# A change to a kernel

A Trainium2 kernel in Tile for eight cores. Each change is traced through the code before it is run; then its result is given, and at the end why.

## The inputs

From the reference program:

~~~python
D_MODEL = 1024
BATCH = 1
SEQ = 1024
DEPTH = 1
CHUNK = 128
SG_HEADS = 8
SG_WIDTH = D_MODEL
SG_HEAD_DIM = SG_WIDTH // SG_HEADS
CV_WIDTH = D_MODEL
CV_K = 31
FFN_DIM = 2816
FFN_K = 3
EPS = 1e-6
IN_COLS = 2 * SG_WIDTH + 2 * CV_WIDTH + 2 * D_MODEL
kernel_name = "hybrid_gmlp_conformer_convffn_encoder"
_drawn_inputs = setup_float32
def setup_float32(seed: int = 0) -> dict:
    key = jax.random.key(0)
    ks = jax.random.split(key, 20)
    f32 = jnp.float32
    L, D = DEPTH, D_MODEL
    def nrm(k, shape, scale):
        return jax.random.normal(k, shape, f32) * scale
    return {
        "x": jax.random.normal(ks[0], (BATCH, SEQ, D), f32),
        "norm1_g": 1.0 + nrm(ks[1], (L, D), 0.02),
        "w_in": nrm(ks[2], (L, D, IN_COLS), D ** -0.5),
        "sg_ln_g": 1.0 + nrm(ks[3], (L, SG_WIDTH), 0.02),
        "sg_ln_b": nrm(ks[4], (L, SG_WIDTH), 0.02),
        "sg_w": nrm(ks[5], (L, SG_HEADS, CHUNK, CHUNK), CHUNK ** -0.5),
        "sg_b": 1.0 + nrm(ks[6], (L, SG_HEADS, CHUNK), 0.1),
        "w_a_out": nrm(ks[7], (L, SG_WIDTH, D), SG_WIDTH ** -0.5),
        "cv_dw_w": nrm(ks[8], (L, CV_K, CV_WIDTH), CV_K ** -0.5),
        "cv_dw_b": nrm(ks[9], (L, CV_WIDTH), 0.02),
        "cv_ln_g": 1.0 + nrm(ks[10], (L, CV_WIDTH), 0.02),
        "cv_ln_b": nrm(ks[11], (L, CV_WIDTH), 0.02),
        "w_b_out": nrm(ks[12], (L, CV_WIDTH, D), CV_WIDTH ** -0.5),
        "w_o": nrm(ks[13], (L, D, D), D ** -0.5),
        "norm2_g": 1.0 + nrm(ks[14], (L, D), 0.02),
        "w_up": nrm(ks[15], (L, D, 2 * FFN_DIM), D ** -0.5),
        "ffn_dw_w": nrm(ks[16], (L, FFN_K, FFN_DIM), FFN_K ** -0.5),
        "ffn_dw_b": nrm(ks[17], (L, FFN_DIM), 0.02),
        "w_down": nrm(ks[18], (L, FFN_DIM, D), FFN_DIM ** -0.5),
        "final_g": 1.0 + nrm(ks[19], (D,), 0.02),
    }
def setup_float32(seed=0):
    import zlib
    import numpy as np
    out = dict(_drawn_inputs(seed))
    spreads = {}
    factors = {'norm1_g': 3.482,
     'sg_ln_g': 8.0,
     'sg_ln_b': 8.0,
     'cv_dw_b': 18.937,
     'cv_ln_g': 62.352,
     'cv_ln_b': 64.0,
     'norm2_g': 12.288,
     'ffn_dw_b': 16.894,
     'final_g': 8.047,
     'sg_b': 3.819}
    for name, (base, spread) in spreads.items():
        noise = np.random.default_rng([zlib.crc32(name.encode()), seed]).standard_normal(out[name].shape)
        drawn = base * np.exp(spread * noise) if base else spread * noise
        out[name] = __import__('jax').numpy.asarray(drawn.astype(out[name].dtype))
    for name, factor in factors.items():
        out[name] = (out[name] * factor).astype(out[name].dtype)
    return out
def setup_inputs():
    return {k: jnp.asarray(v).astype(jnp.bfloat16) for k, v in setup_float32(0).items()}
~~~

## The kernel

This version passes the check below.

~~~python
from contextlib import ExitStack
import concourse.bass as bass
import concourse.tile as tile
from concourse import mybir
from concourse.masks import make_identity
from concourse.replica_groups import get_cc_xor_peer_info
BF = mybir.dt.bfloat16
F32 = mybir.dt.float32
ACT = mybir.ActivationFunctionType
OP = mybir.AluOpType
ALL = ("core_a", "core_b", "hbm")
GROUPS = [list(range(8))]
P = 128
EPS = 1e-6
MB = [128, 128, 96]
def input_shard_spec():
    return {
        "cv_dw_w": (None, None, ALL),
        "cv_dw_b": (None, ALL),
        "ffn_dw_w": (None, None, ALL),
        "ffn_dw_b": (None, ALL),
        "x": (None, ALL, None),
        "w_down": (None, None, ("core_a", "core_b")),
        "final_g": (("core_a", "core_b"),),
    }
def kernel(tc: tile.TileContext, ins: dict, outs: list) -> None:
    nc = tc.nc
    out = outs[0]
    V, A, G, PE, SP = nc.vector, nc.scalar, nc.gpsimd, nc.tensor, nc.sync
    pid = SP.partition_id()
    with ExitStack() as ctx:
        sb = ctx.enter_context(tc.sbuf_pool(name="sb", bufs=1))
        ov = ctx.enter_context(tc.sbuf_pool(name="ov", bufs=1))
        rot = ctx.enter_context(tc.sbuf_pool(name="rot", bufs=2))
        ps = ctx.enter_context(tc.psum_pool(name="ps", bufs=6))
        pst = ctx.enter_context(tc.psum_pool(name="pst", bufs=2))
        ET = mybir.EngineType
        ctx.enter_context(tc.manual_schedule(engines={ET.PE, ET.Activation, ET.DVE, ET.SP, ET.Pool}))
        def after(dma, ins):
            tc.add_manual_dep(
                dma.ins,
                ins.ins.name,
                mybir.DependencyInfo(mybir.DependencyClass.Sync, mybir.DependencyReason.DATA),
                reason="pace",
            )
        def T(shape, dt, name):
            return sb.tile(list(shape), dt, name=name)
        def O(shape, dt, name, kb):
            return ov.tile(list(shape), dt, name=name, offset=int(kb * 1024))
        def MM(shape=(P, 512)):
            return ps.tile(list(shape), F32, tag="mm", name="mm")
        def TP():
            return pst.tile([P, 4, P], BF, tag="tp", name="tp")
        nrecv = T([P, 8, 1024], BF, "nrecv")
        uvrecv = T([P, 8, 256], BF, "uvrecv")
        grecv = T([P, 8, 256], BF, "grecv")
        crecv = T([P, 8, P], BF, "crecv")
        srecv = T([P, 8, 2], F32, "srecv")
        Rb = T([P, 8, P + 1], BF, "Rb")
        arecv = {(b, t): T([P, 8, P], BF, f"arecv{b}{t}") for b in range(3) for t in range(4)}
        res = T([P, 4, 257], F32, "res")
        wa, wb, wo = (T([P, 8, 1024], BF, n) for n in ("wa", "wb", "wo"))
        land = [w[:, :, c : c + 260] for w in (wa, wb) for c in (0, 512)]
        recvs = [t[:] for t in (nrecv, uvrecv, grecv, crecv, srecv, Rb, res, *arecv.values())] + land
        w_in = ins["w_in"]
        xo = T([P, 1024], BF, "xo")
        g1r = T([8, P], BF, "g1r")
        A.dma_start(out=xo[:, 0:512], in_=ins["x"][0, :, 0:512])
        A.dma_start(out=g1r[:], in_=ins["norm1_g"][0].rearrange("(k p) -> k p", p=P))
        SP.dma_start(out=xo[:, 512:1024], in_=ins["x"][0, :, 512:1024])
        win_ag = O([P, 8, 2, P], BF, "win_ag", 0)
        win_uv = O([P, 8, 256], BF, "win_uv", 4)
        win_gg = O([P, 8, 256], BF, "win_gg", 8)
        def wslice(c0, n, k0, k1):
            return w_in[0, k0 * P : k1 * P, bass.ds(pid * n + c0, n)].rearrange("(k p) c -> p k c", p=P)
        def load_ag(k0):
            ds = []
            for gi, c0 in ((1, 3072), (0, 2048)):
                ds.append(SP.dma_start(out=win_ag[:, k0 : k0 + 2, gi, :], in_=wslice(c0, 128, k0, k0 + 2)))
            return ds[0]
        load_ag(0)
        load_ag(2)
        taps = T([32, P], BF, "taps")
        G.memset(taps[:], 0.0)
        warm = T([P, 512], BF, "warm")
        V.memset(warm[:], 0.0)
        wact = T([P, 1], F32, "wact")
        V.memset(wact[:], 0.0)
        A.activation(wact[:], wact[:], ACT.Sqrt)
        ident = T([P, P], BF, "ident")
        make_identity(nc, ident[:])
        mhalf = T([P, 1], F32, "mhalf")
        G.memset(mhalf[:], -0.5)
        epst = T([P, 1], F32, "epst")
        G.memset(epst[:], EPS)
        ones = T([P, P], BF, "ones")
        G.memset(ones[:], 1.0)
        hT = O([P, 1056], BF, "hT", 26.5)
        G.memset(hT[:, 0:15], 0.0)
        G.memset(hT[:, 1039:1056], 0.0)
        def warmup(n, cols=512):
            pm = MM()
            for _ in range(n):
                PE.matmul(pm[:, 0:cols], warm[:, 0:P], warm[:, 0:cols], start=True, stop=True)
        PIECES = [(k, k + 1) for k in range(8)]
        nsems = len(PIECES) + 1 + 5 + 1 + 3 + 5 + 1 + 4
        with tc.collective(replica_groups=GROUPS, shared_outs=recvs, sems=nsems) as cc:
            sems = list(cc.sems)
            def send(dst, src, **kw):
                s = sems.pop()
                n = cc.remote_dma_broadcast_einops(dst, src, remote_sem=s, **kw)
                cc.wait_inc(s, n, acquire=[dst])
            def a2a(dst, src):
                send(dst, src, rearrange="R p S f -> S p R f")
            def ag(dst, src):
                send(dst, src, repeat="R p f -> S p R f")
            def rstd(ssq, n):
                t = rot.tile([P, 1], F32, name="rs_t")
                if n == 2:
                    G.tensor_scalar(t[:], ssq[:, 0:1], ssq[:, 1:2], EPS, OP.add, OP.add)
                else:
                    G.tensor_scalar(t[:], ssq[:, 0:1], EPS, None, OP.add)
                r = rot.tile([P, 1], F32, name="rs_r")
                G.tensor_tensor(r[:], t[:], mhalf[:], OP.pow)
                return r
            def sumsq(src, dst):
                junk = rot.tile([P, 512], BF, name="junk")
                j = junk[:] if len(src.shape) == 2 else junk[:].rearrange("p (q c) -> p q c", q=src.shape[1])
                A.activation(j, src, ACT.Square, scale=1.0 / 32, accum_out=dst)
            nsend = T([P, 8, P], BF, "nsend")
            nfl = nsend[:].rearrange("p a b -> p (a b)")
            def transposes(src, h):
                tp = TP()
                for k in range(4):
                    PE.transpose(tp[:, k, :], src[:, (h * 4 + k) * P : (h * 4 + k + 1) * P], ident[:])
                return tp
            def send_T(src, g, k0, k1):
                tp = TP()
                for k in range(k0, k1):
                    PE.transpose(tp[:, k - k0, :], src[:, k * P : (k + 1) * P], ident[:])
                return send_piece(tp, g, k0, k1)
            def send_piece(tp, g, k0, k1):
                e = V.tensor_tensor(
                    nsend[:, k0:k1, :],
                    tp[:, 0 : k1 - k0, :],
                    g[:, k0:k1].unsqueeze(2).to_broadcast([P, k1 - k0, P]),
                    OP.mult,
                )
                sl = slice(k0 * P, k1 * P)
                ag(nrecv[:, :, sl], nfl[:, sl])
                return e
            def row_of(r):
                dg = rot.tile([P, P], BF, name="dg", bufs=1)
                V.tensor_scalar(dg[:], ident[:], r[:], None, OP.mult)
                rs = rot.tile([P, P + 1], BF, name="rs_row", bufs=1)
                V.tensor_copy(rs[:, P : P + 1], r[:])
                pr = pst.tile([P, P], F32, tag="tp", name="pr")
                PE.matmul(pr[:], ones[:], dg[:], start=True, stop=True)
                rows.append(V.tensor_copy(rs[:, 0:P], pr[:]))
                return rs[:]
            rows = []
            def by4(v):
                return v.rearrange("p (r t) -> p r t", r=4)
            nr = nrecv[:].rearrange("p r (k t) -> p r k t", k=8)
            warmup(4)
            warmup(1, 256)
            pg = pst.tile([P, 8], BF, tag="tp", name="pg")
            PE.transpose(pg[:], g1r[:], ident[0:8, 0:8])
            g1 = T([P, 8], F32, "g1")
            V.tensor_copy(g1[:], pg[:])
            ss1 = T([P, 2], F32, "ss1")
            for i in range(2):
                sumsq(xo[:, i * 512 : (i + 1) * 512], ss1[:, i : i + 1])
            r1 = T([P, 1], F32, "r1")
            for k0, k1 in PIECES:
                e = send_T(xo, g1, k0, k1)
                if k0 < 7:
                    warmup(1, 192)
                if k0 == 2:
                    after(load_ag(4), e)
                if k0 == 5:
                    after(load_ag(6), e)
            A.dma_start(out=taps[0:31, :], in_=ins["cv_dw_w"][0])
            cvb = T([P, 1], BF, "cvb")
            A.dma_start(out=cvb[:], in_=ins["cv_dw_b"].rearrange("o c -> c o"))
            V.tensor_tensor(r1[:], ss1[:, 0:1], ss1[:, 1:2], OP.add)
            A.activation(r1[:], r1[:], ACT.Sqrt, bias=epst[:])
            A.activation(wact[:], mhalf[:], ACT.Gelu_apprx_tanh)
            V.reciprocal(r1[:], r1[:])
            wsc = MM((P, 4, 8))
            for b in range(4):
                for j in range(4):
                    PE.matmul(
                        wsc[32 * j : 32 * j + 32, b, :],
                        taps[:, 32 * b : 32 * b + 32],
                        ident[0:32, 8 * j : 8 * j + 8],
                        start=True,
                        stop=True,
                        tile_position=(0, 32 * j),
                    )
            e4 = T([P, 32], BF, "e4")
            for j in range(4):
                G.tensor_copy(e4[32 * j : 32 * j + 32, :], ident[32 * j : 32 * j + 32, 32 * j : 32 * j + 32])
            warmup(1, 128)
            agmm = []
            acc = {(gi, t): MM() for t in range(2) for gi in (1, 0)}
            for k in range(8):
                for (gi, t), pm in acc.items():
                    m = PE.matmul(
                        pm[:].rearrange("p (r t) -> p r t", r=4),
                        win_ag[:, k, gi, :],
                        nr[:, t * 4 : (t + 1) * 4, k, :],
                        start=(k == 0),
                        stop=(k == 7),
                    )
                    agmm.append(m)
                if k == 1:
                    ag(Rb[:], row_of(r1))
            cw = T([P, 32, 32], BF, "cw")
            V.scalar_tensor_tensor(
                cw[:],
                e4[:].unsqueeze(1).to_broadcast([P, 32, 32]),
                0.5,
                wsc[:].rearrange("p b i -> p (b i)").unsqueeze(2).to_broadcast([P, 32, 32]),
                OP.mult,
                OP.mult,
            )
            for k0 in (0, 4):
                d = SP.dma_start(out=win_uv[:, k0 : k0 + 4, :], in_=wslice(0, 256, k0, k0 + 4))
                if k0 == 0:
                    after(d, rows[-1])
            for k0 in (0, 4):
                d = SP.dma_start(out=win_gg[:, k0 : k0 + 4, :], in_=wslice(4096, 256, k0, k0 + 4))
            sgw = O([P, 8, P], BF, "sgw", 20.5)
            SP.dma_start(out=sgw[:], in_=ins["sg_w"][0].rearrange("h i j -> i h j"))
            def load_rows(w, name):
                v = ins[name][0].rearrange("(r p) c -> p r c", p=P)
                first = None
                for r in range(8):
                    for i in range(2):
                        sl = slice(i * 512, (i + 1) * 512)
                        d = SP.dma_start(out=w[:, r, sl], in_=v[:, r, sl])
                        first = first or d
                return first
            X = O([P, 4, 1032], BF, "X", 12)
            def times_r1(gi, t):
                d = rot.tile([P, 512], BF, name=f"ag{gi}")
                V.tensor_tensor(by4(d[:]), by4(acc[gi, t][:]), Rb[:, 4 * t : 4 * t + 4, 0:P], OP.mult)
                return d
            R1f, R1h = T([P, 8, 1], F32, "R1f"), T([P, 8, 1], F32, "R1h")
            V.tensor_copy(R1f[:], Rb[:, :, P : P + 1])
            V.tensor_scalar(R1h[:], Rb[:, :, P : P + 1], 0.5, None, OP.mult)
            gr = [times_r1(1, 0), times_r1(1, 1)]
            tgs = []
            for t in range(2):
                tgs.append(rot.tile([P, 512], BF, name="tg"))
                A.activation(tgs[t][:], gr[t][:], ACT.Tanh, scale=0.5)
            ar = [times_r1(0, 0), times_r1(0, 1)]
            for t in range(2):
                V.scalar_tensor_tensor(
                    hT[:, 15 + t * 512 : 15 + (t + 1) * 512], tgs[t][:], 1.0, ar[t][:], OP.add, OP.mult
                )
            for j in range(4):
                for b in range(4):
                    (SP if b % 2 else G).dma_start(
                        out=X[32 * j : 32 * j + 32, b, 0:1031],
                        in_=hT[32 * b : 32 * b + 32, 8 * j : 8 * j + 1031],
                    )
            sgb = T([P, 8], BF, "sgb")
            SP.dma_start(out=sgb[:], in_=ins["sg_b"][0].rearrange("h i -> i h"))
            gB, bB = O([P, 1024], BF, "gB", 22.5), O([P, 1024], BF, "bB", 24.5)
            SP.dma_start(out=gB[:], in_=ins["sg_ln_g"].broadcast_to([P, 1024]))
            SP.dma_start(out=bB[:], in_=ins["sg_ln_b"].broadcast_to([P, 1024]))
            cg, cb, g2 = (T([P, 8], BF, n) for n in ("cg", "cb", "g2"))
            for t, n in ((cg, "cv_ln_g"), (cb, "cv_ln_b"), (g2, "norm2_g")):
                SP.dma_start(out=t[:], in_=ins[n][0].rearrange("(k p) -> p k", p=P))
            load_rows(wa, "w_a_out")
            load_rows(wb, "w_b_out")
            load_rows(wo, "w_o")
            wup = T([P, 8, 704], BF, "wup")
            for k0 in range(0, 8, 2):
                for i in range(2):
                    SP.dma_start(
                        out=wup[:, k0 : k0 + 2, i * 352 : (i + 1) * 352],
                        in_=ins["w_up"][0, k0 * P : (k0 + 2) * P, bass.ds(pid * 352 + i * 2816, 352)].rearrange(
                            "(k p) c -> p k c", p=P
                        ),
                    )
            fw, fb = T([P, 3, 3], BF, "fw"), T([P, 3], BF, "fb")
            G.memset(fw[:, 2, :], 0.0)
            G.memset(fb[:, 2:3], 0.0)
            for b in range(3):
                m = MB[b]
                SP.dma_start(out=fw[:m, b, :], in_=ins["ffn_dw_w"][0, :, b * P : b * P + m].rearrange("k c -> c k"))
                SP.dma_start(out=fb[:m, b : b + 1], in_=ins["ffn_dw_b"][:, b * P : b * P + m].rearrange("o c -> c o"))
            fg = T([P, 256], BF, "fg")
            SP.dma_start(out=fg[:], in_=ins["final_g"][:].unsqueeze(0).broadcast_to([P, 256]))
            wd = [T([P, 8, 256], BF, "wd0"), T([P, 8, 256], BF, "wd1"), None]
            wdv = ins["w_down"][0].rearrange("(r f) c -> f r c", r=8)
            def load_wd(b):
                ds = []
                for r in range(0, 8, 4):
                    ds.append(SP.dma_start(out=wd[b][: MB[b], r : r + 4, :], in_=wdv[b * P : b * P + MB[b], r : r + 4, :]))
                if b == 2:
                    for i in range(2):
                        SP.dma_start(
                            out=wd[2][96:128, 3 * i : 3 * i + 3, :],
                            in_=wdv[2 * P : 2 * P + 96, 6 + i, :].rearrange("(j p) d -> p j d", p=32),
                        )
                return ds[0]
            def natural(w, c, mid=None):
                pm = MM((P, 256))
                for k in range(8):
                    if mid and k == 4:
                        mid()
                    PE.matmul(pm[:], nr[:, c, k, :], w[:, k, :], start=(k == 0), stop=(k == 7))
                return pm
            uvsend = O([P, 8, 256], BF, "uvsend", 30.75)
            uv01 = [MM((P, 256)) for _ in range(2)]
            for k0 in (0, 4):
                for c in range(2):
                    for k in range(k0, k0 + 4):
                        PE.matmul(uv01[c][:], nr[:, c, k, :], win_uv[:, k, :], start=(k == 0), stop=(k == 7))
            for c in range(8):
                pm = uv01[c] if c < 2 else natural(win_uv, c)
                A.activation(uvsend[:, c, :], pm[:], ACT.Gelu_apprx_tanh, scale=R1f[:, c, :])
            a2a(uvrecv[:], uvsend[:])
            wsT = O([P, 8, P], BF, "wsT", 28.75)
            for h in range(2):
                tp = TP()
                for k in range(4):
                    PE.transpose(tp[:, k, :], sgw[:, h * 4 + k, :], ident[:])
                V.tensor_copy(wsT[:, h * 4 : h * 4 + 4, :], tp[:])
            csend, csq = T([P, 8, P], BF, "csend"), T([P, 8, P], BF, "csq")
            for t in range(2):
                pc = MM()
                for i in range(8):
                    for b in range(4):
                        PE.matmul(
                            pc[32 * b : 32 * b + 32, :],
                            cw[:, b * 8 + i, :],
                            X[:, b, i + t * 512 : i + t * 512 + 512],
                            start=(i == 0),
                            stop=(i == 7),
                            tile_position=(0, 32 * b),
                        )
                sl = slice(t * 4, t * 4 + 4)
                pv = pc[:].rearrange("p (s t) -> p s t", s=4)
                A.activation(csend[:, sl, :], pv, ACT.Identity, bias=cvb[:, 0:1])
                V.tensor_tensor(csq[:, sl, :], csend[:, sl, :], csend[:, sl, :], OP.mult)
            csem = sems.pop()
            to_all = "R p S f -> S p R f"
            cn_inc = cc.remote_dma_broadcast_einops(crecv[:], csend[:], remote_sem=csem, rearrange=to_all)
            g2f = T([P, 8], F32, "g2f")
            V.tensor_copy(g2f[:], g2[:])
            fwf, fbf = T([P, 3, 3], F32, "fwf"), T([P, 3], F32, "fbf")
            sgbf = T([P, 8], F32, "sgbf")
            V.tensor_copy(sgbf[:], sgb[:])
            cgh, cbh = T([P, 8], F32, "cgh"), T([P, 8], F32, "cbh")
            V.tensor_scalar(cgh[:], cg[:], 0.5, None, OP.mult)
            V.tensor_scalar(cbh[:], cb[:], 0.5, None, OP.mult)
            gsend = O([P, 8, 256], BF, "gsend", 0)
            def gate(c, mid=None):
                A.activation(gsend[:, c, :], natural(win_gg, c, mid)[:], ACT.Tanh, scale=R1h[:, c, :])
            gate(0)
            pstat = MM((P, 8, 2))
            for s in range(8):
                PE.matmul(pstat[:, s, 0:1], csend[:, s, :], ones[:, 0:1], start=True, stop=True)
                PE.matmul(pstat[:, s, 1:2], csq[:, s, :], ones[:, 0:1], start=True, stop=True)
            ssend = T([P, 8, 2], F32, "ssend")
            V.tensor_copy(ssend[:], pstat[:])
            cn_inc += cc.remote_dma_broadcast_einops(srecv[:], ssend[:], remote_sem=csem, rearrange=to_all)
            cc.wait_inc(csem, cn_inc, acquire=[crecv[:], srecv[:]])
            gate(1)
            gate(2)
            gate(3)
            st, mv = T([P, 2, 6], F32, "st"), T([P, 2], F32, "mv")
            vr = uvrecv[:].rearrange("p a b -> p (a b)")
            for i in range(2):
                V.bn_stats(st[:, i, :], vr[:, 1024 + i * 512 : 1536 + i * 512])
            V.bn_aggr(mv[:], st[:])
            rv = rstd(mv[:, 1:2], 1)
            vn = O([P, 1024], BF, "vn", 4)
            V.tensor_scalar(vn[:], vr[:, 1024:2048], mv[:, 0:1], rv[:], OP.subtract, OP.mult)
            V.tensor_tensor(vn[:], vn[:], gB[:], OP.mult)
            V.tensor_tensor(vn[:], vn[:], bB[:], OP.add)
            gate(4)
            gate(5)
            sgu = O([P, 1024], BF, "sgu", 6)
            pmx = []
            for i in range(2):
                pm = MM()
                for j in range(4):
                    h = i * 4 + j
                    PE.matmul(
                        pm[:, j * P : (j + 1) * P], wsT[:, h, :], vn[:, h * P : (h + 1) * P], start=True, stop=True
                    )
                pmx.append(pm)
            tot, sm = T([P, 2], F32, "tot"), T([P, 4], F32, "sm")
            V.tensor_reduce(tot[:], srecv[:].rearrange("p r f -> p f r"), mybir.AxisListType.X, OP.add)
            V.tensor_scalar(sm[:, 0:2], tot[:], 1.0 / 1024, None, OP.mult)
            V.tensor_tensor(sm[:, 2:3], sm[:, 0:1], sm[:, 0:1], OP.mult)
            V.tensor_tensor(sm[:, 3:4], sm[:, 1:2], sm[:, 2:3], OP.subtract)
            V.tensor_scalar(sm[:, 3:4], sm[:, 3:4], 0.0, None, OP.max)
            rc = rstd(sm[:, 3:4], 1)
            for h in range(8):
                if h == 3:
                    dgs = T([P, 2, P], BF, "dgs")
                    V.tensor_scalar(dgs[:, 0, :], ident[:], rc[:], None, OP.mult)
                    V.tensor_scalar(dgs[:, 1, :], dgs[:, 0, :], sm[:, 0:1], None, OP.mult)
                sl = slice(h * P, (h + 1) * P)
                V.scalar_tensor_tensor(
                    sgu[:, sl], pmx[h // 4][:, (h % 4) * P : (h % 4 + 1) * P], sgbf[:, h : h + 1], vr[:, sl], OP.add, OP.mult
                )
            def evac(tp, dst, h, eng=V):
                if eng is A:
                    A.copy(dst[:, h * 4 : h * 4 + 4, :], tp[:])
                else:
                    V.tensor_copy(dst[:, h * 4 : h * 4 + 4, :], tp[:])
            sguT = O([P, 8, P], BF, "sguT", 14)
            gate(6)
            gate(7, lambda: evac(transposes(sgu, 0), sguT, 0, A))
            a2a(grecv[:], gsend[:])
            pb = MM((P, 2, P))
            PE.matmul(pb[:], ones[:], dgs[:], start=True, stop=True)
            rb = T([P, 2, P], BF, "rb")
            V.tensor_copy(rb[:], pb[:])
            wd[2] = O([P, 8, 256], BF, "wd2", 0)
            def gated(pm, r, first, dst):
                V.scalar_tensor_tensor(dst, grecv[:, first + r, :], 1.0, pm, OP.add, OP.mult)
            pya = [MM(), MM()]
            for i, h in ((0, 0), (1, 0), (0, 1), (1, 1)):
                for r in range(h * 4, h * 4 + 4):
                    if i == h == 0 and r == 2:
                        evac(transposes(sgu, 1), sguT, 1, A)
                    PE.matmul(
                        pya[i][:], sguT[:, r, :], wa[:, r, i * 512 : (i + 1) * 512], start=(r == 0), stop=(r == 7)
                    )
            cn, ct, cy = (O([P, 8, P], BF, n, kb) for n, kb in (("cn", 26.5), ("ct", 28.75), ("cy", 30.75)))
            sT = csq
            m1 = O([P, 1024], F32, "m1", 20.5)
            mg = vn
            mT = sguT
            for q in range(2):
                sl = slice(q * 4, q * 4 + 4)
                V.tensor_tensor(cn[:, sl, :], crecv[:, sl, :], rb[:, 0:1, :].to_broadcast([P, 4, P]), OP.mult)
                V.tensor_tensor(cn[:, sl, :], cn[:, sl, :], rb[:, 1:2, :].to_broadcast([P, 4, P]), OP.subtract)
                for r in range(q * 4, q * 4 + 4):
                    A.activation(ct[:, r, :], cn[:, r, :], ACT.Tanh, bias=cbh[:, r : r + 1], scale=cgh[:, r : r + 1])
                    G.tensor_scalar(cy[:, r, :], cn[:, r, :], cgh[:, r : r + 1], cbh[:, r : r + 1], OP.mult, OP.add)
            for q in range(2):
                for r in range(q * 4, q * 4 + 4, 2):
                    V.scalar_tensor_tensor(
                        sT[:, r : r + 2, :], ct[:, r : r + 2, :], 1.0, cy[:, r : r + 2, :], OP.add, OP.mult
                    )
                for r in (2 * q, 2 * q + 1):
                    gated(pya[q][:, (r % 2) * 256 : (r % 2 + 1) * 256], r, 0, m1[:, r * 256 : (r + 1) * 256])
            w2 = wup[:].rearrange("p k (two c) -> p k two c", two=2)
            w2a = O([P, 8, P], BF, "w2a", 32.75)
            G.tensor_copy(w2a[:, :, 0:96], w2[:, :, 0, 256:352])
            G.tensor_copy(w2a[:, :, 96:128], w2[:, :, 1, 320:352])
            pyb = [MM(), MM((P, 256)), MM((P, 256))]
            pho = [MM(), MM()]
            def wb_half():
                for r in range(8):
                    PE.matmul(pyb[0][:], sT[:, r, :], wb[:, r, 0:512], start=(r == 0), stop=(r == 7))
            def wb_quarter(q, r0, r1):
                for r in range(r0, r1):
                    PE.matmul(
                        pyb[q - 1][:],
                        sT[:, r, :],
                        wb[:, r, q * 256 : (q + 1) * 256],
                        start=(r == 0),
                        stop=(r == 7),
                    )
            def wo_mm(i, r0, r1):
                for r in range(r0, r1):
                    PE.matmul(
                        pho[i][:], mT[:, r, :], wo[:, r, i * 512 : (i + 1) * 512], start=(r == 0), stop=(r == 7)
                    )
            def merge(q):
                sl = slice(q * 256, (q + 1) * 256)
                m2 = rot.tile([P, 512], F32, name="f4", bufs=4)
                gated(pyb[0][:, q * 256 : (q + 1) * 256] if q < 2 else pyb[q - 1][:], q, 4, m2[:, 0:256])
                V.tensor_tensor(mg[:, sl], m2[:, 0:256], m1[:, sl], OP.add)
            def turn(q):
                tp = TP()
                for k in range(2):
                    PE.transpose(tp[:, k, :], mg[:, (q * 2 + k) * P : (q * 2 + k + 1) * P], ident[:])
                A.copy(mT[:, q * 2 : q * 2 + 2, :], tp[:, 0:2, :])
            wb_half()
            merge(0)
            merge(1)
            wb_quarter(2, 0, 8)
            turn(0)
            merge(2)
            wb_quarter(3, 0, 4)
            turn(1)
            wb_quarter(3, 4, 8)
            merge(3)
            wo_mm(0, 0, 2)
            turn(2)
            wo_mm(0, 2, 4)
            turn(3)
            wo_mm(0, 4, 8)
            hx = O([P, 4, 257], F32, "hx", 26.5)
            hb = sgu
            ss2 = T([P, 2], F32, "ss2")
            halves = [slice(i * 512, (i + 1) * 512) for i in range(2)]
            def hq(q):
                sl = slice(q * 256, (q + 1) * 256)
                V.scalar_tensor_tensor(
                    hb[:, sl], pho[q // 2][:, (q % 2) * 256 : (q % 2 + 1) * 256], 0.5, xo[:, sl], OP.mult, OP.add
                )
            def hfull(i):
                d = hx[:, 2 * i : 2 * i + 2, 0:256]
                V.scalar_tensor_tensor(
                    d,
                    pho[i][:].rearrange("p (q c) -> p q c", q=2),
                    0.5,
                    xo[:, halves[i]].rearrange("p (q c) -> p q c", q=2),
                    OP.mult,
                    OP.add,
                )
            hq(0)
            hq(1)
            sumsq(hb[:, 0:512], ss2[:, 0:1])
            wo_mm(1, 0, 2)
            send_T(hb, g2f, 0, 1)
            send_T(hb, g2f, 1, 2)
            wo_mm(1, 2, 4)
            send_T(hb, g2f, 2, 4)
            wo_mm(1, 4, 8)
            hq(2)
            hq(3)
            sumsq(hb[:, 512:1024], ss2[:, 1:2])
            send_T(hb, g2f, 4, 6)
            def up(accs, c0, ks):
                for k in ks:
                    for (b, t), pm in accs.items():
                        m = MB[b]
                        PE.matmul(
                            pm[:m].rearrange("p (r t) -> p r t", r=4),
                            wup[:, k, c0 + b * P : c0 + b * P + m],
                            nr[:, t * 4 : (t + 1) * 4, k, :],
                            start=(k == 0),
                            stop=(k == 7),
                        )
            g01 = {(b, t): MM() for b in range(2) for t in range(2)}
            up(g01, 0, range(0, 1))
            send_T(hb, g2f, 6, 8)
            hfull(1)
            hfull(0)
            r2 = rstd(ss2, 2)
            r2k = T([P, 1], F32, "r2k")
            G.tensor_copy(r2k[:], r2[:])
            G.tensor_copy(hx[:, :, 256:257], r2[:].unsqueeze(1).to_broadcast([P, 4, 1]))
            V.tensor_copy(fwf[:], fw[:])
            V.tensor_copy(fbf[:], fb[:])
            gT = [O([P, 1026], BF, f"gT{b}", 34.75 + 2.25 * b) for b in range(3)]
            for b in range(3):
                G.memset(gT[b][:, 0:1], 0.0)
                G.memset(gT[b][:, 1025:1026], 0.0)
            def gate_out(accs):
                for (b, t), pm in accs.items():
                    m = MB[b]
                    sl = slice(t * 512, (t + 1) * 512)
                    V.tensor_tensor(by4(gT[b][:m, 1 + t * 512 : 1 + (t + 1) * 512]), by4(pm[:m]), Rb[:m, 4 * t : 4 * t + 4, 0:P], OP.mult)
            up(g01, 0, range(1, 4))
            ag(Rb[:], row_of(r2k))
            after(load_wd(0), rows[-1])
            load_wd(1)
            load_wd(2)
            rsem = sems.pop()
            for arm in tc.SwitchCoreId([ET.Pool]):
                rank = arm.logical % 8
                ph, f = divmod(rank, 2)
                n = 0
                for x in (2, 4, 6):
                    mate = get_cc_xor_peer_info(arm.logical, x, node_id_4=arm.node_id_4)
                    cc.remote_dma(
                        res[:, ph, :],
                        hx[:, (rank ^ x) // 2, :],
                        remote_sem=rsem,
                        pid=mate.peer_pid,
                        routing_id=mate.peer_routing_id,
                        dma_engine_mask=mate.peer_dma_mask,
                    )
                    n += bin(mate.peer_dma_mask).count("1")
                G.tensor_copy(res[:, ph, :], hx[:, ph, :])
                cc.wait_inc(rsem, n, acquire=[res[:, p, :] for p in range(4) if p != ph])
            up(g01, 0, range(4, 8))
            gate_out(g01)
            asends = {
                (b, t): O([P, 8, P], BF, f"asend{b}{t}", 8 + 2 * (b * 2 + t % 2)) for b in range(3) for t in range(4)
            }
            ge = {(b, t): O([P, 512], BF, f"ge{b}{t}", 20.5 + b * 2 + t) for b in range(3) for t in range(2)}
            acs, pvs = {}, {}
            def tap1(b, t):
                m = MB[b]
                ac = acs[b, t] = rot.tile([P, 512], F32, name="f4", bufs=4)
                A.activation(
                    ac[:m],
                    gT[b][:m, 1 + t * 512 : 513 + t * 512],
                    ACT.Identity,
                    bias=fbf[:m, b : b + 1],
                    scale=fwf[:m, b, 1:2],
                )
            def product(b, t, i):
                m = MB[b]
                o = t * 512 + i
                tmp = rot.tile([P, 512], F32, name="tmp", bufs=2)
                A.activation(tmp[:m], gT[b][:m, o : 512 + o], ACT.Copy, scale=fwf[:m, b, i : i + 1])
                G.tensor_tensor(acs[b, t][:m], acs[b, t][:m], tmp[:m], OP.add)
            def tap(b, t, i):
                m = MB[b]
                o = t * 512 + i
                ac = acs[b, t]
                V.scalar_tensor_tensor(ac[:m], gT[b][:m, o : 512 + o], fwf[:m, b, i : i + 1], ac[:m], OP.mult, OP.add)
            def gelu(b, t):
                A.activation(ge[b, t][: MB[b]], acs[b, t][: MB[b]], ACT.Gelu_apprx_tanh)
            def times_val(b, t, rows, pv):
                sl = slice(t % 2 * 256, t % 2 * 256 + 256)
                V.tensor_tensor(
                    asends[b, t][rows, 0:2, :],
                    ge[b, t // 2][rows, sl].rearrange("p (s t) -> p s t", s=2),
                    pv[:, sl].rearrange("p (s t) -> p s t", s=2),
                    OP.mult,
                )
            def spread(b, t):
                m = MB[b]
                src = asends[b, t][:m, 0:2, :].rearrange("p s t -> p (s t)").unsqueeze(1).to_broadcast([m, 3, 256])
                dst = asends[b, t][:m, 2:8, :].rearrange("p (q s) t -> p q (s t)", q=3)
                if (b, t) in ((1, 1), (0, 3)):
                    A.copy(dst, src)
                else:
                    (G if (b, t) in ((0, 1), (2, 2), (2, 3)) else V).tensor_copy(dst, src)
            def phase(t, order):
                sem, n, ends = sems.pop(), 0, []
                for b in order:
                    third(t) if b == 2 else whole(b, t)
                    dst, src = pair(b, t)
                    n += cc.remote_dma_broadcast_einops(dst, src, remote_sem=sem, rearrange=to_all)
                    ends.append(dst)
                cc.wait_inc(sem, n, acquire=ends)
            def fold(t, copy):
                a = arecv[2, t]
                for r in range(6):
                    c = 32 * (r % 3)
                    copy(a[96:128, r, :], a[c : c + 32, 6 + r // 3, :])
            def pair(b, t):
                return arecv[b, t][: MB[b]], asends[b, t][: MB[b]]
            def values(b, t):
                pvs[b, t] = MM() if (b, t) != (1, 1) else pst.tile([P, 512], F32, tag="tp", name="pv")
                up({(b, t): pvs[b, t]}, 352, range(8))
            pA = [MM(), MM()]
            for t in range(2):
                for k in range(8):
                    PE.matmul(
                        pA[t][:].rearrange("p (r t) -> p r t", r=4),
                        w2a[:, k, :],
                        nr[:, t * 4 : (t + 1) * 4, k, :],
                        start=(k == 0),
                        stop=(k == 7),
                    )
            pB = MM()
            for k in range(8):
                for t in range(2):
                    PE.matmul(
                        pB[64 * t : 64 * t + 64].rearrange("p (r t) -> p r t", r=4),
                        w2[:, k, 1, 256:320],
                        nr[:, t * 4 : (t + 1) * 4, k, :],
                        start=(k == 0),
                        stop=(k == 7),
                        tile_position=(0, 64 * t),
                    )
            values(0, 0)
            values(1, 0)
            values(0, 1)
            values(1, 1)
            def gate2(t):
                sl = slice(t * 512, (t + 1) * 512)
                V.tensor_tensor(by4(gT[2][0:96, 1 + t * 512 : 1 + (t + 1) * 512]), by4(pA[t][0:96]), Rb[0:96, 4 * t : 4 * t + 4, 0:P], OP.mult)
            def third(t):
                times_val(2, t, slice(0, 64), pB[64 * (t // 2) : 64 * (t // 2) + 64])
                times_val(2, t, slice(64, 96), pA[t // 2][96:128])
                spread(2, t)
            def whole(b, t):
                times_val(b, t, slice(0, P), pvs[b, t // 2][:])
                spread(b, t)
            for b in range(2):
                tap1(b, 0)
            for i in (0, 2):
                for b in range(2):
                    tap(b, 0, i)
            tap1(0, 1)
            product(0, 1, 0)
            product(0, 1, 2)
            gate2(0)
            gelu(0, 0)
            gate2(1)
            gelu(1, 0)
            tap1(2, 0)
            tap(2, 0, 0)
            tap(2, 0, 2)
            tap1(2, 1)
            gelu(2, 0)
            tap(2, 1, 0)
            tap1(1, 1)
            product(1, 1, 0)
            product(1, 1, 2)
            phase(0, (2, 0))
            tap(2, 1, 2)
            gelu(0, 1)
            whole(1, 0)
            a2a(*pair(1, 0))
            gelu(2, 1)
            gelu(1, 1)
            fold(0, A.copy)
            phase(1, (2, 0, 1))
            fold(1, A.copy)
            phase(2, (0, 1, 2))
            phase(3, (0, 1, 2))
            cols = [[(0, 256)]] * 3 + [[(0, 128), (128, 256)]]
            def ssv(t):
                n = len(cols[t])
                return land[t][:, :, 256 : 256 + 2 * n].bitcast(F32)
            def down(t, i, between=None):
                c0, c1 = cols[t][i]
                n = c1 - c0
                py = MM((P, 256)) if t else pst.tile([P, 256], F32, tag="tp", name="py")
                for b in range(3):
                    slots = 6 if b == 2 else 8
                    for r in range(slots):
                        PE.matmul(
                            py[:, 0:n],
                            arecv[b, t][:, r, :],
                            wd[b][:, r, c0:c1],
                            start=(b == 0 and r == 0),
                            stop=(b == 2 and r == slots - 1),
                        )
                y = rot.tile([P, 256], F32, name="y")
                V.scalar_tensor_tensor(y[:, 0:n], py[:, 0:n], res[:, t, 256:257], res[:, t, c0:c1], OP.mult, OP.add)
                if between:
                    between()
                junk = rot.tile([P, 512], BF, name="junk")
                A.activation(junk[:, 0:n], y[:, 0:n], ACT.Square, scale=1.0 / 32, accum_out=ssv(t)[:, 0, i : i + 1])
                V.tensor_tensor(land[t][:, 0, c0:c1], y[:, 0:n], fg[:, c0:c1], OP.mult)
            def peers_of(arm):
                rank = arm.logical % 8
                return rank, [
                    get_cc_xor_peer_info(arm.logical - rank + r, r, node_id_4=arm.node_id_4) for r in range(1, 8)
                ]
            def give(arm, t, i, sem):
                rank, peers = peers_of(arm)
                c0, c1 = cols[t][i]
                if c1 == 256:
                    c1 += 2 * len(cols[t])
                if rank:
                    me = peers[rank - 1]
                    cc.remote_dma(
                        land[t][:, rank, c0:c1].bitcast(F32),
                        land[t][:, 0, c0:c1].bitcast(F32),
                        remote_sem=sem,
                        pid=me.peer_pid,
                        routing_id=me.peer_routing_id,
                        dma_engine_mask=me.peer_dma_mask,
                    )
            def take(arm, t):
                rank, peers = peers_of(arm)
                w = 256 + 2 * len(cols[t])
                if not rank:
                    n = sum(bin(p.peer_dma_mask).count("1") for p in peers)
                    cc.wait_inc(fsem[t], len(cols[t]) * n, acquire=[land[t][:, 1:8, 0:w]])
                else:
                    G.memset(land[t][:, 1:8, 256:w], 0.0)
            def rows_of(t, f):
                return land[t][:, :, 0:256].rearrange("p (q f) d -> p f q d", f=2)[:, f]
            def sums(ts):
                s1 = rot.tile([P, 4], F32, name="s1", bufs=3)
                for j, t in enumerate(ts):
                    v = ssv(t).rearrange("p (q f) a -> p f q a", f=2)
                    d = s1[:, 2 * j : 2 * j + 2]
                    if len(cols[t]) == 1:
                        V.tensor_reduce(d, v[:, :, :, 0], mybir.AxisListType.X, OP.add)
                    else:
                        V.tensor_reduce(d, v, mybir.AxisListType.XY, OP.add)
                s1 = s1[:, 0 : 2 * len(ts)]
                A.activation(s1, s1, ACT.Sqrt, bias=epst[:])
                return s1
            def inverse(s1):
                r3 = rot.tile([P, 2], F32, name="r3", bufs=4)
                V.reciprocal(r3[:], s1)
                return r3
            def normalize(t, f, r, eng=V):
                if eng is A:
                    A.activation(rows_of(t, f), rows_of(t, f), ACT.Copy, scale=r)
                else:
                    eng.tensor_scalar(rows_of(t, f), rows_of(t, f), r, None, OP.mult)
            def store(*blocks):
                with tc.If(pid == 0):
                    for t, f in blocks:
                        r0 = (2 * t + f) * P
                        SP.dma_start(out=out[0, r0 : r0 + P, :].rearrange("p (q d) -> p q d", q=4), in_=rows_of(t, f))
            fsem = [sems.pop() for _ in range(4)]
            def exchange(gives, takes=()):
                for arm in tc.SwitchCoreId([ET.Pool]):
                    for t, i in gives:
                        give(arm, t, i, fsem[t])
                    for t in takes:
                        take(arm, t)
            down(0, 0)
            wsq = T([P, 1], F32, "wsq")
            A.activation(wsq[:], mhalf[:], ACT.Sqrt, scale=-1.0)
            down(1, 0)
            exchange([(0, 0), (1, 0)], takes=(0, 1))
            fold(2, V.tensor_copy)
            fold(3, V.tensor_copy)
            root = sums((0,))
            ra = rot.tile([P, 2], F32, name="r3", bufs=4)
            down(2, 0, lambda: V.reciprocal(ra[:], root))
            exchange([(2, 0)], takes=(2, 3))
            normalize(0, 0, ra[:, 0:1])
            root1 = sums((1,))
            normalize(0, 1, ra[:, 1:2])
            store((0, 0), (0, 1))
            rb1 = rot.tile([P, 2], F32, name="r3", bufs=4)
            def first():
                V.reciprocal(rb1[:], root1)
                normalize(1, 0, rb1[:, 0:1])
            down(3, 0, first)
            down(3, 1)
            exchange([(3, 0), (3, 1)])
            root2 = sums((2,))
            normalize(1, 1, rb1[:, 1:2])
            for t in (2, 3):
                r3 = inverse(root2 if t == 2 else sums((3,)))
                normalize(t, 0, r3[:, 0:1])
                normalize(t, 1, r3[:, 1:2])
            store(*[(t, f) for t in (1, 2, 3) for f in range(2)])
~~~

## The check

Each version is built for the chip and then run in the instruction-level simulator with its race detector on. The run must end, and the outputs must be finite and agree with the reference within bounds. A version can fail by a data race, a semaphore race, a deadlock, NaN or inf, wrong values, a read of memory that it has not written, or a refusal by the build. The simulator fills memory that was never written with NaN and refuses most reads of bytes that still belong to an earlier tile. Tile gives a tile its slot at its first write; tiles of one tag take their slots in the order in which the code first writes them, while other ready work may be reordered; a deadlock over slots is found when the kernel is built.

## Change 1, to the kernel above

~~~diff
--- before.py
+++ after.py
@@ -65,9 +65,9 @@
         w_in = ins["w_in"]
         xo = T([P, 1024], BF, "xo")
         g1r = T([8, P], BF, "g1r")
-        A.dma_start(out=xo[:, 0:512], in_=ins["x"][0, :, 0:512])
+        SP.dma_start(out=xo[:, 0:512], in_=ins["x"][0, :, 0:512])
         A.dma_start(out=g1r[:], in_=ins["norm1_g"][0].rearrange("(k p) -> k p", p=P))
-        SP.dma_start(out=xo[:, 512:1024], in_=ins["x"][0, :, 512:1024])
+        A.dma_start(out=xo[:, 512:1024], in_=ins["x"][0, :, 512:1024])
         win_ag = O([P, 8, 2, P], BF, "win_ag", 0)
         win_uv = O([P, 8, 256], BF, "win_uv", 4)
         win_gg = O([P, 8, 256], BF, "win_gg", 8)
@@ -186,6 +186,14 @@
             V.tensor_tensor(r1[:], ss1[:, 0:1], ss1[:, 1:2], OP.add)
             A.activation(r1[:], r1[:], ACT.Sqrt, bias=epst[:])
             A.activation(wact[:], mhalf[:], ACT.Gelu_apprx_tanh)
+            vecs = T([32, P], BF, "vecs")
+            for i, v in enumerate((ins["norm2_g"], ins["cv_ln_g"], ins["cv_ln_b"])):
+                A.dma_start(out=vecs[8 * i : 8 * i + 8, :], in_=v[0].rearrange("(k p) -> k p", p=P))
+            A.dma_start(out=vecs[24:32, :], in_=ins["sg_b"][0])
+            fvec = T([4, 384], BF, "fvec")
+            G.memset(fvec[:, 352:384], 0.0)
+            A.dma_start(out=fvec[0:3, 0:352], in_=ins["ffn_dw_w"][0])
+            A.dma_start(out=fvec[3:4, 0:352], in_=ins["ffn_dw_b"][:, :])
             V.reciprocal(r1[:], r1[:])
             wsc = MM((P, 4, 8))
             for b in range(4):
@@ -266,35 +274,27 @@
                         out=X[32 * j : 32 * j + 32, b, 0:1031],
                         in_=hT[32 * b : 32 * b + 32, 8 * j : 8 * j + 1031],
                     )
-            sgb = T([P, 8], BF, "sgb")
-            SP.dma_start(out=sgb[:], in_=ins["sg_b"][0].rearrange("h i -> i h"))
             gB, bB = O([P, 1024], BF, "gB", 22.5), O([P, 1024], BF, "bB", 24.5)
             SP.dma_start(out=gB[:], in_=ins["sg_ln_g"].broadcast_to([P, 1024]))
             SP.dma_start(out=bB[:], in_=ins["sg_ln_b"].broadcast_to([P, 1024]))
-            cg, cb, g2 = (T([P, 8], BF, n) for n in ("cg", "cb", "g2"))
-            for t, n in ((cg, "cv_ln_g"), (cb, "cv_ln_b"), (g2, "norm2_g")):
-                SP.dma_start(out=t[:], in_=ins[n][0].rearrange("(k p) -> p k", p=P))
             load_rows(wa, "w_a_out")
             load_rows(wb, "w_b_out")
             load_rows(wo, "w_o")
             wup = T([P, 8, 704], BF, "wup")
-            for k0 in range(0, 8, 2):
+            def load_wup(k0):
+                ds = []
                 for i in range(2):
-                    SP.dma_start(
-                        out=wup[:, k0 : k0 + 2, i * 352 : (i + 1) * 352],
-                        in_=ins["w_up"][0, k0 * P : (k0 + 2) * P, bass.ds(pid * 352 + i * 2816, 352)].rearrange(
-                            "(k p) c -> p k c", p=P
-                        ),
-                    )
-            fw, fb = T([P, 3, 3], BF, "fw"), T([P, 3], BF, "fb")
-            G.memset(fw[:, 2, :], 0.0)
-            G.memset(fb[:, 2:3], 0.0)
-            for b in range(3):
-                m = MB[b]
-                SP.dma_start(out=fw[:m, b, :], in_=ins["ffn_dw_w"][0, :, b * P : b * P + m].rearrange("k c -> c k"))
-                SP.dma_start(out=fb[:m, b : b + 1], in_=ins["ffn_dw_b"][:, b * P : b * P + m].rearrange("o c -> c o"))
-            fg = T([P, 256], BF, "fg")
-            SP.dma_start(out=fg[:], in_=ins["final_g"][:].unsqueeze(0).broadcast_to([P, 256]))
+                    ds.append(
+                        SP.dma_start(
+                            out=wup[:, k0 : k0 + 2, i * 352 : (i + 1) * 352],
+                            in_=ins["w_up"][0, k0 * P : (k0 + 2) * P, bass.ds(pid * 352 + i * 2816, 352)].rearrange(
+                                "(k p) c -> p k c", p=P
+                            ),
+                        )
+                    )
+                return ds[0]
+            for k0 in (0, 2, 4):
+                load_wup(k0)
             wd = [T([P, 8, 256], BF, "wd0"), T([P, 8, 256], BF, "wd1"), None]
             wdv = ins["w_down"][0].rearrange("(r f) c -> f r c", r=8)
             def load_wd(b):
@@ -331,6 +331,17 @@
                 for k in range(4):
                     PE.transpose(tp[:, k, :], sgw[:, h * 4 + k, :], ident[:])
                 V.tensor_copy(wsT[:, h * 4 : h * 4 + 4, :], tp[:])
+            pv_ = pst.tile([P, 4, 8], BF, tag="tp", name="pv_")
+            PE.transpose(pv_[:].rearrange("p a b -> p (a b)"), vecs[:], ident[0:32, 0:32])
+            pf = pst.tile([P, 3, 4], BF, tag="tp", name="pf")
+            for b in range(3):
+                PE.transpose(pf[:, b, :], fvec[:, b * P : (b + 1) * P], ident[0:4, 0:4])
+            g2f, cgh, cbh, sgbf = (T([P, 8], F32, n) for n in ("g2f", "cgh", "cbh", "sgbf"))
+            for i, (d, c) in enumerate(((g2f, 1.0), (cgh, 0.5), (cbh, 0.5), (sgbf, 1.0))):
+                V.tensor_scalar(d[:], pv_[:, i, :], c, None, OP.mult)
+            fwf, fbf = T([P, 3, 3], F32, "fwf"), T([P, 3], F32, "fbf")
+            V.tensor_copy(fwf[:], pf[:, :, 0:3])
+            V.tensor_copy(fbf[:], pf[:, :, 3])
             csend, csq = T([P, 8, P], BF, "csend"), T([P, 8, P], BF, "csq")
             for t in range(2):
                 pc = MM()
@@ -351,14 +362,6 @@
             csem = sems.pop()
             to_all = "R p S f -> S p R f"
             cn_inc = cc.remote_dma_broadcast_einops(crecv[:], csend[:], remote_sem=csem, rearrange=to_all)
-            g2f = T([P, 8], F32, "g2f")
-            V.tensor_copy(g2f[:], g2[:])
-            fwf, fbf = T([P, 3, 3], F32, "fwf"), T([P, 3], F32, "fbf")
-            sgbf = T([P, 8], F32, "sgbf")
-            V.tensor_copy(sgbf[:], sgb[:])
-            cgh, cbh = T([P, 8], F32, "cgh"), T([P, 8], F32, "cbh")
-            V.tensor_scalar(cgh[:], cg[:], 0.5, None, OP.mult)
-            V.tensor_scalar(cbh[:], cb[:], 0.5, None, OP.mult)
             gsend = O([P, 8, 256], BF, "gsend", 0)
             def gate(c, mid=None):
                 A.activation(gsend[:, c, :], natural(win_gg, c, mid)[:], ACT.Tanh, scale=R1h[:, c, :])
@@ -534,7 +537,7 @@
             hq(2)
             hq(3)
             sumsq(hb[:, 512:1024], ss2[:, 1:2])
-            send_T(hb, g2f, 4, 6)
+            after(load_wup(6), send_T(hb, g2f, 4, 6))
             def up(accs, c0, ks):
                 for k in ks:
                     for (b, t), pm in accs.items():
@@ -555,8 +558,6 @@
             r2k = T([P, 1], F32, "r2k")
             G.tensor_copy(r2k[:], r2[:])
             G.tensor_copy(hx[:, :, 256:257], r2[:].unsqueeze(1).to_broadcast([P, 4, 1]))
-            V.tensor_copy(fwf[:], fw[:])
-            V.tensor_copy(fbf[:], fb[:])
             gT = [O([P, 1026], BF, f"gT{b}", 34.75 + 2.25 * b) for b in range(3)]
             for b in range(3):
                 G.memset(gT[b][:, 0:1], 0.0)
@@ -571,6 +572,8 @@
             after(load_wd(0), rows[-1])
             load_wd(1)
             load_wd(2)
+            fg = T([P, 256], BF, "fg")
+            SP.dma_start(out=fg[:], in_=ins["final_g"][:].unsqueeze(0).broadcast_to([P, 256]))
             rsem = sems.pop()
             for arm in tc.SwitchCoreId([ET.Pool]):
                 rank = arm.logical % 8
~~~

### Trace

**1. The diff, hunk by hunk.**
- Hunk 1: the two halves of `xo` swap issuing queues, A and SP.
- Hunk 2: new `vecs` [32,128] BF with four A DMAs; new `fvec` [4,384] BF with a Pool memset and two A DMAs.
- Hunk 3: the loads of `sgb`, `cg`, `cb`, `g2`, `fw`, `fb`, `fg` go. The `wup` load becomes `load_wup(k0)`, called for 0, 2, 4.
- Hunk 4: new PSUM tiles `pv_`, `pf` (pool `pst`, tag `tp`, 2 slots), four transposes, and `g2f`, `cgh`, `cbh`, `sgbf`, `fwf`, `fbf` made from them.
- Hunk 5: the old makers of `g2f`, `sgbf`, `cgh`, `cbh` and the allocations of `fwf`, `fbf` go.
- Hunk 6: `after(load_wup(6), send_T(hb, g2f, 4, 6))`.
- Hunk 7: the copies `fw`→`fwf` and `fb`→`fbf` go.
- Hunk 8: `fg` is allocated and loaded after `load_wd(2)`.

**2. `xo` halves.** Columns 0:512 now come through SP and 512:1024 through A. Either queue may issue a plain load. The swap is harmless.

**3. `vecs` contents.** For i=0, rows 0:8 get `norm2_g[0]` as `(k p) -> k p`, [8,128]. For i=1, rows 8:16 get `cv_ln_g`; for i=2, rows 16:24 get `cv_ln_b`. Rows 24:32 get `sg_b[0]`, [8,128]. None of the four names is in `input_shard_spec`, so each has its full 1024 values. All 32 rows are written. Compute reads them from partition 0 only; the starts 8, 16 and 24 are DMA destinations, not engine operands.

**4. `fvec` contents.** `ffn_dw_w` is sharded on its last axis: 2816/8 = 352, so `[0]` is [3,352] and fills rows 0:3, columns 0:352. `ffn_dw_b[:, :]` is [1,352] and fills row 3. The memset writes columns 352:384 of four rows from partition 0. The sum is 384 columns by 4 rows, with no hole and no overlap.

**5. The new transposes.** `PE.transpose(pv_..., vecs[:], ident[0:32, 0:32])` has input [32,128], output [128,32], BF to BF. Viewed as [P,4,8], `pv_[:, 0, k]` is norm2_g at k*128+p, which the old `"(k p) -> p k"` load gave; `pv_[:, 3, h]` is sg_b[h,p].
For `pf`, b=0 takes columns 0:128, b=1 128:256, b=2 256:384; each output is [128,4] at byte offset 0, 8 or 16. The Trainium skill's PSUM page says a 2-byte transpose writes pairs as whole 4-byte words and lands right for unit steps, even runs and 4-byte starts. Four elements starting at multiples of 8 bytes meet that. `pf[p,b,0:3]` is tap k at channel b*128+p, and `pf[p,b,3]` the bias, as `fw` and `fb` were.

**6. Slots of tag `tp`.** Do two more tiles in a two-slot tag lock up? The writes go in order: two `TP()` tiles of `sgw`, each evacuated by `V.tensor_copy(wsT...)`, then `pv_`, then `pf`. `pv_` needs the first `TP()` released, whose copy stands earlier on V. `pf` needs the second, likewise. Their own readers are the four `V.tensor_scalar` and two `V.tensor_copy`, none of which needs a later PE instruction. The next `TP()` is in `gate(7, ...)`. No circle of waits forms.

**7. Operands of the evacuations.** `V.tensor_scalar(d[:], pv_[:, i, :], c, None, OP.mult)` reads one PSUM tensor and writes fp32 SBUF. The old 1.0 and 0.5 factors are kept. The two strided reads of `pf` into `fwf` and `fbf` are ordinary VectorE reads at 2-byte alignment. First uses (`send_T(hb, g2f, ...)`, the `cbh`/`cgh` activations, `sgbf` in the `sgu` loop, `tap1`) all come later under the same names.

**8. Removed names and `fg`.** `sgb`, `cg`, `cb`, `g2`, `fw`, `fb` have no remaining reader. `fg` is read first in `down`, well after its new load. No explicit wait belonged to the removed DMAs.

**9. The forward edge.** Python evaluates `load_wup(6)` before `send_T(hb, g2f, 4, 6)`. The SP DMA is therefore traced first and given a dependency on a V multiply traced after it. Can that circle? The multiply needs the transposes of `hb`, hence `hq(2)`, `pho[1]`, `mT`, `wo`; those loads precede the DMA on SP. Nothing there reads `wup` rows 6:8, and `load_wd(0)` comes later still. The printed lines show no cycle, though how the builder treats an edge to a later instruction is not printed.

**10. Readers of `wup` before the late load.** The last quarter, `wup[:, 6:8, :]`, is now written only in hunk 6, after `sumsq(hb[:, 512:1024], ...)`. Which readers come earlier? `up(g01, 0, range(0, 1))` is after it and reads k=0 only; `range(4, 8)` is later still, and so is `values`. One other view exists: `w2 = wup[:].rearrange("p k (two c) -> p k two c", two=2)`. Its first readers are
`G.tensor_copy(w2a[:, :, 0:96], w2[:, :, 0, 256:352])` and
`G.tensor_copy(w2a[:, :, 96:128], w2[:, :, 1, 320:352])`.
These stand before `wb_half()`, and the diff does not move them. The `:` in the second position runs k from 0 to 7. For k=0, columns 256:352 and 672:704 came from `load_wup(0)`; for k=4, from `load_wup(4)`; for k=6 and 7 no instruction has written them.

**11. Could order save it?** Tile takes dependencies from trace order. At the two Pool copies the only earlier writers of `wup` are the loads 0, 2 and 4; `load_wup(6)` is traced later and becomes a write that must follow the reads. Its added edge holds it behind the multiply besides. So on every schedule the copies see rows 6 and 7 unwritten. `wup` is a `T` tile of its own with no offset given, so no earlier data stands in for them.

**12. Where it leads.** `w2a[:, 6:8, :]` takes NaN fill, and the `pA` matmuls at k=6 and 7 would carry it into `gate2`, `third(t)` and the output. The read on Pool comes before all of that.

**13. Weighing.** Steps 2 to 8 close: the packed vectors and the moved `fg` are sound. The forward edge of step 9 is only a possible trouble. The read of step 10 is certain: two Pool copies read a quarter of `wup` before the DMA that fills it. The forecast is a failure by a read of memory never written, with NaN as its later trace.

Verdict before the run: it reads memory that it has not written, or goes out of bounds (chance of passing: 4 in 100).

### Result

The version read memory that it had not written, or went out of bounds.

~~~text
concourse.bass_interp.WorkerFailure: Worker process crashed during simulation: 2 (exit code 1), 3 (exit code 1), 4 (exit code 1), 5 (exit code 1), 6 (exit code 1), 7 (exit code 1)
Worker 2 raised RuntimeError: Attempt to read data for sbuf tensor wup_427 (id: 66) accessed memory that's partially uninitialized
(The other workers' errors are in this exception's `raised`, and on stderr.)
~~~

## Trying a fix

Step 10: `wup_427` is `wup`, and its unwritten part is `wup[:, 6:8, :]`, read by the two Pool copies into `w2a` before `load_wup(6)`. They must follow that load yet precede `pA`; beside `up(g01, 0, range(4, 8))` the late load stays late.

~~~diff
--- before.py
+++ after.py
@@ -460,7 +460,4 @@
                     gated(pya[q][:, (r % 2) * 256 : (r % 2 + 1) * 256], r, 0, m1[:, r * 256 : (r + 1) * 256])
             w2 = wup[:].rearrange("p k (two c) -> p k two c", two=2)
-            w2a = O([P, 8, P], BF, "w2a", 32.75)
-            G.tensor_copy(w2a[:, :, 0:96], w2[:, :, 0, 256:352])
-            G.tensor_copy(w2a[:, :, 96:128], w2[:, :, 1, 320:352])
             pyb = [MM(), MM((P, 256)), MM((P, 256))]
             pho = [MM(), MM()]
@@ -593,4 +590,7 @@
                 G.tensor_copy(res[:, ph, :], hx[:, ph, :])
                 cc.wait_inc(rsem, n, acquire=[res[:, p, :] for p in range(4) if p != ph])
+            w2a = O([P, 8, P], BF, "w2a", 32.75)
+            G.tensor_copy(w2a[:, :, 0:96], w2[:, :, 0, 256:352])
+            G.tensor_copy(w2a[:, :, 96:128], w2[:, :, 1, 320:352])
             up(g01, 0, range(4, 8))
             gate_out(g01)
~~~

All four loads of `wup` now precede the copies in the trace, so Tile makes Pool wait for them. `w2a` covers 32.75 to 34.75 KiB, clear of `cy`, `hx` and `gT0`; only the finished `uvsend` overlaps it. The load waits for a V multiply that needs neither copy, so no circle appears. The forward edge got through the build, but its run past this point is untested and is the main risk. Chance of passing: 86 in 100.

The patched version passed the check.

The run confirms that the reordered copies read only written rows of `wup`, and that the late load with its forward edge builds and completes; the patched version was not run on a chip. It cures the fault. The copies of rows 0 to 5 give up their early place and stand behind Pool's later work. By the code, those copies could keep the early place, with only rows 6 and 7 copied late, or all could follow `load_wup(6)` directly.

## Why change 1 failed

The deciding rule is the check's own: a `tensor_copy` that reads SBUF bytes that nothing has written is refused. Before the change the loop `for k0 in range(0, 8, 2)` protected the two copies: it traced its eight DMAs, two for each of the four values of `k0`, ahead of them.

A chip would be harmed too by the code's order, though this was not run: `w2a` would keep whatever lay in `wup` rows 6 and 7, no line copies it again, and `pA` multiplies by it.

The trace in hindsight. The forecast was right. Step 10 decided it, by following the view `w2` back to `wup` and running its second index to k=6 and 7. Step 11 fixed that no schedule could help.

Step 9 left open how the builder treats an edge to an instruction traced later. The patched version keeps `after(load_wup(6), send_T(hb, g2f, 4, 6))`, so that edge builds and runs in the simulator. It also keeps the packed `vecs` and `fvec` transposes and the moved `fg`, and its passing agrees with steps 2 to 8, though no run tested those hunks alone. The NaN path of step 12 was not run: the simulator stopped at the read.

To carry over. When part of a tile's load is moved later, list every reader of the tile, including those through a rearranged view such as `w2`, and run each reader's full index range against the loads traced before it.
